# A change to a kernel

A Trainium2 kernel in raw Bass. Each change is traced through the code before it is run; then its result is given, and at the end why.

## The inputs

From the reference program:

~~~python
D_MODEL = 2048
BATCH = 1
SEQ = 256
DEPTH = 2
HEAD_DIM = 128
ATTN_WIDTH = D_MODEL // 2
N_HEADS_A = ATTN_WIDTH // HEAD_DIM
IDX_HEADS = 16
IDX_DIM = 64
INDEX_TOPK = 256
Q_BLOCK = 128
REL_BUCKETS = 32
REL_MAX_DIST = 128
CONV_CH = D_MODEL // 2
CONV_WIDTH = 31
POOL_WINDOWS = (2, 4, 8, 16)
POOL_GROUPS = len(POOL_WINDOWS)
POOL_CH = D_MODEL // POOL_GROUPS
N_GROUPS = 4
EXPERTS_PER_GROUP = 4
N_EXPERTS = N_GROUPS * EXPERTS_PER_GROUP
EXPERT_FF = D_MODEL // 4
INNER_TOPK = 2
IN_SPLITS = (ATTN_WIDTH, HEAD_DIM, HEAD_DIM, IDX_HEADS * IDX_DIM, IDX_DIM, IDX_HEADS, 2 * CONV_CH)
IN_WIDTH = sum(IN_SPLITS)
MIX_WIDTH = ATTN_WIDTH + CONV_CH
N_EVEN = (DEPTH + 1) // 2
N_ODD = DEPTH // 2
NORM_EPS = 1e-6
kernel_name = "dsa_conformer_pool_hmoe_hybrid"
_drawn_inputs = setup_inputs
def setup_inputs(seed: int = 0) -> dict:
    key = jax.random.key(seed)
    ks = jax.random.split(key, 24)
    def nrm(k, shape, scale):
        return jax.random.normal(k, shape, jnp.float32) * scale
    def gain(k, shape):
        return 1.0 + 0.05 * jax.random.normal(k, shape, jnp.float32)
    return {
        "x": nrm(ks[0], (BATCH, SEQ, D_MODEL), 1.0),
        "rel_bias": nrm(ks[1], (REL_BUCKETS, N_HEADS_A), 0.5),
        "mix_norm_e": gain(ks[2], (N_EVEN, D_MODEL)),
        "w_in_e": nrm(ks[3], (N_EVEN, D_MODEL, IN_WIDTH), D_MODEL ** -0.5),
        "q_norm_e": gain(ks[4], (N_EVEN, HEAD_DIM)),
        "k_norm_e": gain(ks[5], (N_EVEN, HEAD_DIM)),
        "conv_w_e": nrm(ks[6], (N_EVEN, CONV_WIDTH, CONV_CH), CONV_WIDTH ** -0.5),
        "conv_b_e": nrm(ks[7], (N_EVEN, CONV_CH), 0.02),
        "conv_ln_g_e": gain(ks[8], (N_EVEN, CONV_CH)),
        "conv_ln_b_e": nrm(ks[9], (N_EVEN, CONV_CH), 0.02),
        "w_out_e": nrm(ks[10], (N_EVEN, MIX_WIDTH, D_MODEL), MIX_WIDTH ** -0.5),
        "mix_norm_o": gain(ks[11], (N_ODD, D_MODEL)),
        "pool_w_o": nrm(ks[12], (N_ODD, POOL_GROUPS, POOL_CH, POOL_CH), POOL_CH ** -0.5),
        "pool_scale_o": gain(ks[13], (N_ODD, D_MODEL)),
        "ffn_norm": gain(ks[14], (DEPTH, D_MODEL)),
        "router_group_w": nrm(ks[15], (DEPTH, D_MODEL, N_GROUPS), D_MODEL ** -0.5),
        "router_group_b": nrm(ks[16], (DEPTH, N_GROUPS), 0.01),
        "router_expert_w": nrm(ks[17], (DEPTH, D_MODEL, N_EXPERTS), D_MODEL ** -0.5),
        "router_expert_b": nrm(ks[18], (DEPTH, N_EXPERTS), 0.01),
        "w_gate": nrm(ks[19], (DEPTH, N_EXPERTS, D_MODEL, EXPERT_FF), D_MODEL ** -0.5),
        "w_up": nrm(ks[20], (DEPTH, N_EXPERTS, D_MODEL, EXPERT_FF), D_MODEL ** -0.5),
        "w_down": nrm(ks[21], (DEPTH, N_EXPERTS, EXPERT_FF, D_MODEL), EXPERT_FF ** -0.5),
    }
def setup_inputs(seed=0):
    import zlib
    import numpy as np
    out = dict(_drawn_inputs(seed))
    spreads = {}
    factors = {'q_norm_e': 2.822,
     'k_norm_e': 2.755,
     'conv_ln_b_e': 3.107,
     'router_group_b': 3.613,
     'router_expert_b': 4.706}
    for name, (base, spread) in spreads.items():
        noise = np.random.default_rng([zlib.crc32(name.encode()), seed]).standard_normal(out[name].shape)
        drawn = base * np.exp(spread * noise) if base else spread * noise
        out[name] = __import__('jax').numpy.asarray(drawn.astype(out[name].dtype))
    for name, factor in factors.items():
        out[name] = (out[name] * factor).astype(out[name].dtype)
    return out
~~~

## The kernel

This version passes the check below. Parts that the changes do not touch are left out, as marked.

~~~python
from contextlib import ExitStack
import numpy as np
import concourse.bass as bass
from concourse import mybir
ALU = mybir.AluOpType
ACT = mybir.ActivationFunctionType
F32 = mybir.dt.float32
I32 = mybir.dt.int32
F32R = mybir.dt.float32r
X = mybir.AxisListType.X
P = 128
D = 2048
SEQ = 256
NT = SEQ // P
KC = D // P
HEADS, HD = 8, 128
# ... lines 17 to 36 left out
KVW = 256
IKW = 80
RING = 8
BLK = 4 * 512
HALF = BLK // 2
# ... lines 42 to 44 left out
UNITS = [(0, "g"), (0, "u"), (1, "g"), (0, "d"), (1, "u"), (2, "g"), (1, "d"), (2, "u"), (3, "g"), (2, "d"),
# ... lines 46 to 54 left out
def mixer0_jobs():
# ... lines 56 to 58 left out
    jobs += [("a1", (0, 1)), ("g1", (4, 5)), ("q0", (2, 3)), ("q1", (0, 1))]
# ... lines 60 to 62 left out
    jobs += [(f"oT{i}", (4 + i,)) for i in range(4)]
    jobs += [("wa0", (2, 3)), ("wa1", (0, 1)), ("wa2", (4, 5)), ("wa3", (6, 7)), ("mean", (2,)), ("var", (3,)), ("rstd", (2,))]
    jobs += [("wc0", (0, 1)), ("wc1", (4, 5)), ("wc2", (6, 7)), ("wc3", (0, 1))]
    return jobs
JOBS = mixer0_jobs()
# ... lines 68 to 77 stand in the diff
def indexer_heads(i):
    if i < 4:
        return 0, [8 * (i // 2) + 2 * m + i % 2 for m in range(4)]
    i -= 4
    return 1, [4 * (i // 2) + 2 * m + i % 2 for m in range(2)]
def build(nc, a):
    x_in, out = a["x"], a["out"]
    ctx = ExitStack()
    with ctx:
        def sb(name, shape, dt=F32):
            return ctx.enter_context(nc.sbuf_tensor(name, shape, dt))
        def sem(name):
            return ctx.enter_context(nc.semaphore(name))
        x_sb = sb("x_sb", [P, NT, D])
        xn = sb("xn", [P, NT * D])
        split_hi = sb("split_hi", [P, SPLITS, HALF], F32R)
        split_lo = sb("split_lo", [P, SPLITS, HALF], F32R)
        cat = sb("cat", [P, 4 * D], F32R)
        ring = sb("ring", [P, RING, BLK])
# ... lines 97 to 110 left out
        before = const_sb[:, P:2 * P]
# ... lines 112 to 126 left out
        STAGES = 3
        GAIN_AT = CC * (PAD + SEQ) + CC * SEQ
        gain, _ = cut(GAIN_AT, D)
# ... lines 130 to 143 left out
        hsq, o = cut(o, NT, HEADS)
        hms, o = cut(o, NT, HEADS)
        hrs, o = cut(o, NT, HEADS)
        smax, o = cut(o, NT, HEADS)
        ssum, o = cut(o, NT, HEADS)
        srec, o = cut(o, NT, HEADS)
        bias_sb = xn[:, NT * HEADS * HD:].rearrange("p (h s) -> p h s", h=HEADS)
        logits0 = il_relu.rearrange("p a b -> p (a b)").rearrange("p (h s) -> p h s", h=HEADS)
# ... lines 152 to 159 left out
        qn = xn[:, 0:NT * HEADS * HD].rearrange("p (t c) -> p t c", t=NT)
        qT = iqT
        pT0 = qn.rearrange("p t c -> p (t c)")[:, 0:HEADS * P]
        pT1 = iqT.rearrange("p a b -> p (a b)").rearrange("p (s c) -> p s c", s=2)
        def cat_cut(at, a, b):
# ... lines 165 to 171 stand in the diff
        y = [cat[:, (2 + i) * D:(3 + i) * D] for i in range(2)]
        scale_bc = gain
        next_gain, o2 = cut(0, D)
        mixed, o2 = cut(o2, 2, 512)
        band, _ = cut(GAIN_AT + D + STAGES * 512, NT, 4 * SEQ)
        hT32, _ = cut(0, KC, SEQ)
        stage, end = cut(GAIN_AT + D, STAGES, 512)
# ... lines 179 to 203 left out
        rel_sb = conv.rearrange("p a b -> p (a b)")[0:BUCKETS, 1024:1024 + HEADS]
        bias_row = conv.rearrange("p a b -> p (a b)")[0:HEADS, 1536:2048]
        npass_i = sb("npass_i", [P, 4], I32)
        ps = ctx.enter_context(nc.psum_tensor("ps", [P, 8, 512], F32))
# ... lines 208 to 253 left out
        oT_out = sem("oT_out")
        attn_lo = sem("attn_lo")
# ... lines 256 to 264 left out
        mixer_in = [sem(f"mixer_in{s}") for s in range(RING)]
        mixer_hi = sem("mixer_hi")
        mixer_lo = sem("mixer_lo")
        mixer_used = sem("mixer_used")
        pool_hi = sem("pool_hi")
        pool_lo = sem("pool_lo")
        normed_hi = sem("normed_hi")
        conv_hi = sem("conv_hi")
# ... lines 273 to 278 stand in the diff
        pooled_hi = sem("pooled_hi")
        pool_in = [sem(f"pool_in{s}") for s in range(NG)]
        moe = []
        for l in range(2):
            moe.append({n: sem(f"{n}_{l}") for n in (
# ... lines 284 to 287 left out
            moe[l]["in"] = [sem(f"moe_in{l}_{s}") for s in range(RING)]
# ... lines 289 to 293 left out
        def kvi_block(kq):
            def parts(slot):
                out = []
                for h in range(2):
                    rows = slice(4 * kq + 2 * h, 4 * kq + 2 * h + 2)
                    both = ring[:, slot, h * HALF:h * HALF + 2 * (KVW + IKW)].rearrange("p (k n) -> p k n", k=2)
                    out.append((both[:, :, 0:KVW], w_in[:, rows, K0:K0 + KVW]))
                    out.append((both[:, :, KVW:KVW + IKW], w_in[:, rows, IK0:IK0 + IKW]))
# ... lines 302 to 309 left out
        DIRECT0 = len(mixer_blocks)
        for half in (0, 2):
            mixer_blocks += [out_block(half + q, n) for n in range(4) for q in range(2)]
        NMIX = len(mixer_blocks)
        MOE0 = [NMIX, NMIX + ROUND + NG]
        POOL0 = NMIX + ROUND
# ... lines 316 to 321 stand in the diff
            e, kind = UNITS[j // 4]
            name, rows = {"g": ("w_gate", KC), "u": ("w_up", KC), "d": ("w_down", FC)}[kind]
            w = a[name][l].rearrange("e (p k) n -> p e (k n)", k=rows)
            return w[:, bass.ds(g * EPG + e, 1), (j % 4) * BLK:(j % 4 + 1) * BLK]
        def unit_done(eng, l, p, e, kind):
            eng.wait_ge(moe[l]["used"], p * (2 * PASS_BLOCKS) + (8 * (UNITS.index((e, kind)) + 1) + SPLITS))
        def moe_slot(l, j):
            return (MOE0[l] + j) % RING
# ... lines 330 to 335 stand in the diff
        for i in range(12):
            heads_before.append(heads_before[-1] + len(indexer_heads(i)[1]))
        def emptied(name):
            kind, i = name.rstrip("0123456789"), int(name[-1] if name[-1].isdigit() else 0)
            if name in ("il10", "il11"):
                i = int(name[2:])
            return {"a": (u_done, i + 1), "g": (th_done, i + 1), "flip": (bias_out, i + 1), "kvi": (k_scaled, 2), "iq": (iq_out, i + 1),
# ... lines 343 to 349 stand in the diff
                    .then_inc(router_in, 16)
                eng.dma_start(router_b[:, cols], a[f"router_{name}_b"][l:l + 1, :].partition_broadcast(P)) \
                    .then_inc(router_in, 16)
        block = ctx.enter_context(nc.Block())
        @block.sync
        def _(sp):
            for t in range(NT):
                sp.dma_start(x_sb[:, t, :], x_in[0, t * P:(t + 1) * P, :]).then_inc(x_loaded[t], 16)
            sp.dma_start(gain, a["mix_norm_e"].partition_broadcast(P)).then_inc(gain_in, 16)
            def small_loads():
                for dst, name in ((rel_sb, "rel_bias"), (one_hot, "one_hot")):
                    sp.dma_start(dst, a[name]).then_inc(rows_in, 16)
                row = lambda name, n: a[name][0].rearrange("(c p) -> c p", p=P)
                for at, src, n in ((V_CB, row("conv_b_e", CC), CC), (V_LG, row("conv_ln_g_e", CC), CC),
                                   (V_LB, row("conv_ln_b_e", CC), CC), (V_QN, a["q_norm_e"], 1),
                                   (V_KN, a["k_norm_e"], 1)):
                    sp.dma_start(vec_rows[at:at + n, 0, :], src).then_inc(rows_in, 16)
                taps = a["conv_w_e"][0].rearrange("w (c p) -> (w c) p", p=P)
                for h in range(2):
                    sp.dma_start(vec_rows[0:CW_HALF, 1 + h, :], taps[h * CW_HALF:(h + 1) * CW_HALF, :]).then_inc(rows_in, 16)
                load_router(sp, 0)
            for b, parts in enumerate(mixer_blocks):
                s = b % RING
# ... lines 373 to 379 stand in the diff
                sp.dma_start(ring[:, moe_slot(l, j):moe_slot(l, j) + 1, :], moe_source(l, g, j)) \
                    .then_inc(moe[l]["in"][moe_slot(l, j)], 16)
            def stream_round(l, base):
                split = moe[l]["lo"]
                with sp.Fori(0, NG - 1) as g:
                    for j in range(RING, PASS_BLOCKS):
                        sp.wait_ge(split, g * (2 * PASS_BLOCKS) + 2 * (base + j - RING + 1))
                        if UNITS[j // 4] == (0, "d") and j % 4 == 0:
                            sp.sem_inc(down_started, 1)
                        load_moe(l, g, j)
                    for j in range(RING):
                        sp.wait_ge(split, g * (2 * PASS_BLOCKS) + 2 * (base + PASS_BLOCKS + j - RING + 1))
                        load_moe(l, g + 1, j)
                for j in range(RING, PASS_BLOCKS):
                    sp.wait_ge(split, 2 * ((NG - 1) * PASS_BLOCKS + base + j - RING + 1))
                    load_moe(l, NG - 1, j)
            for l in range(2):
# ... lines 397 to 403 stand in the diff
                        sp.wait_ge(pool_lo, 2 * (owner - POOL0 + 1))
                    load_moe(l, 0, j)
                stream_round(l, 0)
                sp.wait_ge(moe[l]["route_done"], 1)
                more = sp.value_load(npass_i[0:1, 2 * l + 1:2 * l + 2], min_val=0, max_val=NG)
                with sp.If(more > 0):
                    for j in range(RING):
                        sp.wait_ge(moe[l]["lo"], 2 * (ROUND + j - RING + 1))
                        load_moe(l, 0, j)
                    stream_round(l, ROUND)
                if l == 0:
                    splits_more = more * (2 * PASS_BLOCKS)
                    for g in range(NG):
                        sp.wait_ge(moe[0]["lo"], splits_more + 2 * (ROUND - RING + g + 1))
                        sp.dma_start(ring[:, (POOL0 + g) % RING, :].rearrange("p (k n) -> p k n", k=4),
                                     a["pool_w_o"][0, g].rearrange("(k p) n -> p k n", p=P)) \
                            .then_inc(pool_in[g], 16)
                else:
                    for i in range(8):
                        t, b = i // 4, i % 4
                        sp.wait_ge(moe[1]["x_moved"], more * 8 + (8 * (NG - 1) + i + 2))
                        cols = slice(b * 512, (b + 1) * 512)
                        sp.dma_start(out[0, t * P:(t + 1) * P, cols], x_sb[:, t, cols]).then_inc(x_stored, 16)
            sp.wait_ge(x_stored, 16 * 8)
        @block.gpsimd
        def _(pool):
            def root(i):
                pool.wait_ge(sum_done, i + 1)
                nc.gpsimd.tensor_scalar(meansq[:, i], sumsq[:, i], 1.0 / D, EPS, ALU.mult, ALU.add) \
# ... lines 433 to 436 left out
            def head_root(n, dst, tmp, src, width):
                nc.gpsimd.tensor_scalar(tmp, src, 1.0 / HD, EPS, ALU.mult, ALU.add).then_inc(head_ms, 1)
# ... lines 439 to 444 left out
            for i in range(2):
                for t in range(NT):
                    pool.wait_ge(hsq_done, NT * i + t + 1)
                    heads = slice(4 * i, 4 * i + 4)
# ... lines 449 to 467 left out
        def _(act):
            def copy(out, in_, scale=1.0):
                return nc.scalar.activation(out, in_, ACT.Copy, scale=scale)
            act.dma_start(const_sb[:], a["const"]).then_inc(ident_in, 16)
            def norm(i, blocks):
                for t, b, signal, count in blocks:
                    act.wait_ge(signal, count)
                    nc.scalar.activation(xn[:, t * D + b * 512:t * D + (b + 1) * 512], x_sb[:, t, b * 512:(b + 1) * 512],
# ... lines 476 to 479 left out
            norm(0, [(t, b, x_loaded[t], 16) for t in range(NT) for b in range(4)])
            def wait_job(name):
                wait_for_job(act, name)
# ... lines 483 to 489 stand in the diff
                        act.wait_ge(mixer_used, u - SPLITS + 1)
                    copy(split_hi[:, u % SPLITS, 0:n], raw_half(b % RING, u % 2, n)).then_inc(mixer_hi, 1)
                at[0] = end
            def split_past(name, more):
                split_to(STREAM_END[name] + more)
            for q in range(8):
                t, kq = q // 4, q % 4
                act.wait_ge(xT_done, q + 1)
                copy(hT[0][:, 4 * kq:4 * kq + 4, t * P:(t + 1) * P],
                     ps[:, q, :].rearrange("p (k s) -> p k s", k=4)).then_inc(normed_hi, 1)
            def gate_tanh(i):
# ... lines 501 to 503 left out
                first = BANKS[f"g{i}"][0]
# ... lines 505 to 508 left out
            copy(vec_sb[:, 0:V_LG], ps[:, 2, 0:V_LG])
            copy(vec_sb[:, V_LG:V_QN], ps[:, 2, V_LG:V_QN], 0.5)
            copy(vec_sb[:, V_QN:V_ROWS], ps[:, 2, V_QN:V_ROWS])
            copy(cw_sb[:], ps[:, 2, 64:64 + CW_ROWS], 0.5).then_inc(vec_out, 1)
            act.wait_ge(vec_done, 2)
            copy(bias_row, ps[0:HEADS, 3, :]).then_inc(vec_out, 1)
            act.wait_ge(vec_out, 2)
            act.dma_start(bias_dram, bias_row).then_inc(bias_stored, 16)
            split_past("a0", 4)
            act.wait_ge(bias_stored, 16)
            act.dma_start(bias_up, bass.AP(tensor=bias_dram.tensor, offset=0,
                                           ap=[[1, P], [512, HEADS], [1, SEQ]])).then_inc(bias_loaded, 16)
            split_past("g0", 3)
            gate_tanh(0)
            def flipped_out(i):
                wait_job(f"flip{i}")
                copy(bias_sb[:, 4 * i:4 * i + 4, :].rearrange("p h s -> p (h s)"),
# ... lines 526 to 533 left out
            for h in range(2):
                copy(ik2[:, :, h * ID:(h + 1) * ID], ps[:, 6:8, KVW:KVW + ID])
            copy(iw_sb, ps[:, 6:8, KVW + ID:KVW + IKW], IH ** -0.5 * ID ** -0.5).then_inc(kvi_out, 1)
# ... lines 537 to 540 left out
            split_past("kvi", 7)
            wait_job("kT")
            copy(kT, ps[:, 0, 0:SEQ], vec_sb[:, V_KN:V_KN + 1])
            copy(ikT, ps[:, 0, SEQ:2 * SEQ]).then_inc(kT_out, 1)
            def iq_copy(i):
                wait_job(f"iq{i}")
                first = BANKS[f"iq{i}"][0]
                copy(iqT[:, 4 * i:4 * i + 4, :].rearrange("p c s -> p (c s)"),
                     ps[:, first:first + 2, :].rearrange("p b n -> p (b n)")).then_inc(iq_out, 1)
            split_past("iq0", 2)
            iq_copy(0)
            split_past("iq1", 2)
            iq_copy(1)
            for i in range(12):
                split_past("iq1", 4 + i)
# ... lines 556 to 558 left out
                nc.scalar.activation(il_relu[:, i % 2, :], ps[:, BANKS[f"il{i}"][0], :], ACT.Relu).then_inc(relu_done, 1)
            split_past("g1", 3)
            gate_tanh(1)
            def q_squares(i):
                wait_job(f"q{i}")
                for t in range(NT):
                    nc.scalar.activation(qn[:, t, 512 * i:512 * i + 512], ps[:, BANKS[f"q{i}"][t], :], ACT.Square).then_inc(qsq_done, 1)
            def q_out(i):
                t, hq = i // 2, i % 2
                wait_job(f"qT{i}")
                copy(qT[:, 4 * hq:4 * hq + 4, t * P:(t + 1) * P],
                     ps[:, BANKS[f"qT{i}"][0], :].rearrange("p (h s) -> p h s", h=4),
# ... lines 571 to 577 stand in the diff
            for t, lg in enumerate((logits0, bias_sb)):
                act.wait_ge(logit_step, 5 + 3 * t)
                for h in range(HEADS):
# ... lines 581 to 583 left out
            for t, lg in enumerate((logits0, bias_sb)):
                act.wait_ge(prob_step, t + 1)
                for h in range(HEADS):
                    last = copy(lg[:, h, :], lg[:, h, :], srec[:, t, h:h + 1])
                last.then_inc(prob_done, 1)
            for i in range(6):
# ... lines 590 to 607 stand in the diff
            for j in range(4):
                act.wait_ge(ln_step, 5 + j)
                for c in (2 * j, 2 * j + 1):
# ... lines 611 to 620 left out
            split_to(STREAM_END["wc3"])
            def moe_act(l):
# ... lines 623 to 629 left out
                for q in range(0, 8, 2):
                    t, kq = q // 4, q % 4
                    act.wait_ge(xT_done, 8 * (1 + l) + q + 1)
                    copy(hT32[:, 4 * kq:4 * kq + 4, t * P:(t + 1) * P], ps[:, q, :].rearrange("p (k s) -> p k s", k=4)) \
                        .then_inc(xT_out, 1)
                def split(p, first, last):
                    for u in range(first, last):
                        if u % 2 == 0:
                            act.wait_ge(m["in"][moe_slot(l, u // 2)],
                                        p * (16 * PASS_BLOCKS // RING) + 16 * (u // 2 // RING + 1))
                        act.wait_ge(m["used"], p * (2 * PASS_BLOCKS) + (u + 1))
                        copy(split_hi[:, u % SPLITS, :], raw_half(moe_slot(l, u // 2), u % 2)).then_inc(m["hi"], 1)
# ... lines 642 to 657 left out
                def y_hi():
                    for b in range(4):
                        copy(y[0][:, b * 512:(b + 1) * 512], ps[:, BANK_Y + b, :]).then_inc(m["y_hi"], 1)
                def one_pass(p, first_pass=False):
                    def turned(e):
                        act.wait_ge(m["actT_done"], p * EPG + (e + 1))
                        copy(actT[0], ps[:, BANK_T, :].rearrange("p (k s) -> p k s", k=FC)).then_inc(m["actT_hi"], 1)
# ... lines 665 to 671 left out
                    for u in range(4, 19):
                        split(p, u, u + 1)
                        if not first_pass and u - 3 in SCATTER_AT:
# ... lines 675 to 680 left out
                            copy(stage[:, i % STAGES, :], ps[:, BANK_Y + i % 4, :]).then_inc(m["staged"], 1)
# ... lines 682 to 685 left out
                    copy(comb_slot, ps[:, BANK_T, NT * P:NT * P + EPG]).then_inc(m["misc_out"], 1)
# ... lines 687 to 714 left out
            for u in range(2 * NG):
                if u == SPLITS:
                    for i in range(8):
                        act.wait_ge(dT_done, i + 1)
                        copy(dT[0][:, 2 * i:2 * i + 2, :], ps[:, i, :].rearrange("p (c s) -> p c s", c=2)).then_inc(pooled_hi, 1)
# ... lines 720 to 723 left out
                copy(split_hi[:, u % SPLITS, :], raw_half((POOL0 + u // 2) % RING, u % 2)).then_inc(pool_hi, 1)
            moe_act(1)
        @block.vector
        def _(dve):
# ... lines 728 to 736 left out
            def norm(i, permuted):
# ... lines 738 to 744 left out
                for n in range(4):
                    t, h = (n // 2, n % 2) if permuted else (n % 2, n // 2)
                    dst, src, by = xn[:, t * D:(t + 1) * D], x_sb[:, t, :], next_gain if i == 3 else gain
                    if permuted:
                        half = slice(8 * h, 8 * h + 8)
                        dst = dst.rearrange("p (k j) -> p k j", k=KC)[:, half, :]
                        src, by = [z.rearrange("p (j k) -> p k j", k=KC)[:, half, :] for z in (src, by)]
                    else:
                        half = slice(h * D // 2, (h + 1) * D // 2)
                        dst, src, by = dst[:, half], src[:, half], by[:, half]
                    stt(out=dst, in0=src, scalar=rstd[:, i, t:t + 1], in1=by, op0=ALU.mult, op1=ALU.mult).then_inc(xn_done, 1)
            def low(dst, full, hi):
                return tt(dst, full, hi.bitcast(F32), ALU.subtract)
            def split_channels():
                for q in range(8):
                    t, kq = q // 4, q % 4
                    at = (slice(None), slice(4 * kq, 4 * kq + 4), slice(t * P, (t + 1) * P))
                    dve.wait_ge(normed_hi, q + 1)
                    low(hT[1][at], ps[:, q, :].rearrange("p (k s) -> p k s", k=4), hT[0][at]).then_inc(xT_out, 1)
# ... lines 764 to 776 left out
            def convolve(more):
                end = min(at[1] + more, taps_open[0])
                for n in range(at[1], end):
                    c, w = conv_ops[n]
                    tap = cw_sb[:, w * CC + c:w * CC + c + 1]
                    if w == 0:
                        ts(conv[:, c, :], uT[:, c, 0:SEQ], tap, vec_sb[:, V_CB + c:V_CB + c + 1], ALU.mult, ALU.add) \
                            .then_inc(conv_step, 1)
                    else:
                        dve.wait_ge(conv_step, n - 1)
                        stt(out=conv[:, c, :], in0=uT[:, c, w:w + SEQ], scalar=tap, in1=conv[:, c, :],
                            op0=ALU.mult, op1=ALU.add).then_inc(conv_step, 1)
# ... lines 789 to 795 stand in the diff
                    convolve(taps)
                at[0] = end
            def split_past(name, more, taps=0):
                split_to(STREAM_END[name] + more, taps)
            def gated_input(i):
                wait_job(f"a{i}")
                dve.wait_ge(th_done, i + 1)
                first = BANKS[f"a{i}"][0]
# ... lines 804 to 808 left out
            def normalise_q(i):
# ... lines 810 to 814 left out
                convolve(2)
                for t in range(NT):
                    dve.wait_ge(head_rs, 2 + NT * i + t)
                    r = hrs[:, t, 4 * i:4 * i + 4].unsqueeze(2).to_broadcast([P, 4, HD])
                    tt(qn[:, t, 512 * i:512 * i + 512].rearrange("p (h d) -> p h d", h=4),
                       ps[:, BANKS[f"q{i}"][t], :].rearrange("p (h d) -> p h d", h=4), r, ALU.mult).then_inc(qn_done, 1)
            nc.vector.memset(uT[:, :, 0:PAD], 0.0)
            split_past("g0", 3)
            dve.wait_ge(vec_out, 1)
            gated_input(0)
            split_past("kvi", 3, 2)
# ... lines 826 to 848 left out
            for r in range(TOPK // 8):
                split_past("g1", r)
                if r == 4:
                    gated_input(1)
                for t in range(NT):
                    S = (t + 1) * P
                    src = picked if r else score
                    if r:
                        dve.wait_ge(topk_step, n - 2)
                    nc.vector.max(top8[:, t, :], src[:, t, 0:S]).then_inc(topk_step, 1)
                    n += 1
                    dve.wait_ge(topk_step, n)
                    nc.vector.match_replace(picked[:, t, 0:S], top8[:, t, :], src[:, t, 0:S], TAKEN).then_inc(topk_step, 1)
                    n += 1
            split_past("q0", 0)
# ... lines 864 to 872 left out
            split_past("q0", 1)
            dve.wait_ge(topk_step, n + 4)
            dve.wait_ge(bias_out, 2)
            for t, (dst, src) in enumerate(((logits0, bias_sb[:, :, P:SEQ]), (bias_sb, bias_sb))):
                S = (t + 1) * P
                tt(dst, src, picked[:, t, 0:S].unsqueeze(1).to_broadcast([P, HEADS, S]), ALU.add).then_inc(logit_step, 1)
                dve.wait_ge(logit_step, t + 1)
            split_past("q0", 3)
# ... lines 881 to 887 stand in the diff
                wait_job(f"lg{t}")
                first, end = BANKS[f"lg{t}"][0], BANKS[f"lg{t}"][-1] + 1
                src = ps[:, first:end, :].rearrange("p b n -> p (b n)")
                stt(out=flat, in0=src, scalar=HD ** -0.5, in1=flat, op0=ALU.mult, op1=ALU.add).then_inc(logit_step, 1)
# ... lines 892 to 894 left out
                ts(smax[:, t, :], hms[:, t, :], -1.0, None, ALU.mult).then_inc(logit_step, 1)
            for t in range(NT):
                convolve(8)
# ... lines 898 to 910 stand in the diff
            def add_job(name):
                wait_job(name)
# ... lines 913 to 921 stand in the diff
            dve.wait_ge(ln_step, 1)
# ... lines 923 to 929 stand in the diff
            for t in range(NT):
                ts(rstd_diag[:, t, :], ident, rstd_conv[:, t:t + 1], None, ALU.mult).then_inc(diag_done, 1)
            add_job("wa3")
            def scale_conv(j):
# ... lines 934 to 936 left out
                tt(two, two, ps[:, BANKS["rstd"][0], 0:SEQ].unsqueeze(1).to_broadcast([P, 2, SEQ]), ALU.mult).then_inc(ln_step, 1)
# ... lines 938 to 942 left out
            def lo_of_conv(j):
                dve.wait_ge(conv_hi, j + 1)
                two = slice(2 * j, 2 * j + 2)
                low(convT[1][:, two, :], conv[:, two, :], convT[0][:, two, :]).then_inc(conv_lo, 1)
# ... lines 947 to 958 left out
            for n in range(4):
                split_past(f"wc{n}", min(2, 4 * (3 - n)))
                if n == 0:
                    dve.wait_ge(x_added, 8)
                add_job(f"wc{n}")
            def moe_dve(l):
# ... lines 965 to 989 left out
                src = ps[:, 2, 0:64].rearrange("p (t c) -> p t c", t=NT)[:, :, 0:20]
# ... lines 991 to 1044 left out
                def slots_lo(p, q):
                    dve.wait_ge(m["slots_hi"], p * 4 + (q + 1))
                    part = (slice(None), slice(4 * q, 4 * q + 4))
                    low(hgT[1][part], ps[:, GATHER_BANK[q], :].rearrange("p (k s) -> p k s", k=4), hgT[0][part]) \
                        .then_inc(m["gather_out"], 1)
                def y_lo(p, b):
                    dve.wait_ge(m["y_hi"], p * 4 + (b + 1))
                    cols = slice(b * 512, (b + 1) * 512)
                    low(y[1][:, cols], ps[:, BANK_Y + b, :], y[0][:, cols]).then_inc(m["y_lo"], 1)
# ... lines 1054 to 1060 left out
                def one_pass(p, first_pass=False):
# ... lines 1062 to 1073 left out
                    def turned_lo(e):
                        dve.wait_ge(m["actT_hi"], p * EPG + (e + 1))
                        low(actT[1], ps[:, BANK_T, :].rearrange("p (k s) -> p k s", k=FC), actT[0]).then_inc(m["actT_out"], 1)
# ... lines 1077 to 1143 left out
        def _(pe):
            mm = nc.tensor.matmul
# ... lines 1146 to 1149 left out
            def turn_vectors():
# ... lines 1151 to 1155 left out
                mm(ps[0:HEADS, 3, :], rel_sb, one_hot, start=True, stop=True).then_inc(vec_done, 1)
# ... lines 1157 to 1165 left out
            def start_job(name):
                for b in BANKS[name]:
                    if (owner := owner_before(name, b)) is not None:
                        signal, count = emptied(owner)
                        pe.wait_ge(signal, count)
# ... lines 1171 to 1179 left out
            def next_unit(k, n, off=0):
                pe.wait_ge(mixer_lo, stream[0] + 1)
# ... lines 1182 to 1186 left out
            def channels_job(name, between=lambda q: None):
                start_job(name)
                for q in range(8):
                    between(q)
                    w = next_unit(2, 512)
                    for k in range(2):
                        first, end = q == 0 and k == 0, q == 7 and k == 1
                        for c in range(4):
                            last = product(ps[:, BANKS[name][c // 2], (c % 2) * SEQ:(c % 2 + 1) * SEQ],
                                           pick_parts(w, ALL, k, slice(c * P, (c + 1) * P)), pick_parts(hT, ALL, 2 * q + k),
                                           first and c % 2 == 0, end, skip_group_check=True)
                    last.then_inc(mixer_used, 1)
            def tokens_job(name, between=lambda q: None):
                start_job(name)
                for q in range(8):
                    between(q)
                    w = next_unit(2, 512)
                    for k in range(2):
                        for t, b in enumerate(BANKS[name]):
                            last = product(ps[:, b, :], pick_parts(hT, ALL, 2 * q + k, slice(t * P, (t + 1) * P)),
                                           pick_parts(w, ALL, k), q == 0 and k == 0, q == 7 and k == 1)
                    last.then_inc(mixer_used, 1)
            def kvi_job(between):
                start_job("kvi")
                for q in range(8):
                    between(q)
                    w = next_unit(2, KVW + IKW)
                    for k in range(2):
                        for t, b in enumerate(BANKS["kvi"]):
                            last = product(ps[:, b, 0:KVW + IKW], pick_parts(hT, ALL, 2 * q + k, slice(t * P, (t + 1) * P)),
                                           pick_parts(w, ALL, k), q == 0 and k == 0, q == 7 and k == 1)
                    last.then_inc(mixer_used, 1)
            def out_job(name, parts, between=lambda q: None):
                start_job(name)
                for q in range(4):
                    between(q)
                    w = next_unit(2, 512)
                    for k in range(2):
                        for t, b in enumerate(BANKS[name]):
# ... lines 1226 to 1231 stand in the diff
                for t in range(NT):
                    turn(ps[:, 0, t * P:(t + 1) * P], k_sb[:, t, :])
                for t in range(NT):
                    last = turn(ps[:, 0, SEQ + t * P:SEQ + (t + 1) * P], ik2[:, t, :])
                last.then_inc(job_done, 1)
            def flip_bias(i):
# ... lines 1238 to 1240 left out
                for c in range(2):
                    heads = slice(4 * i + 2 * c, 4 * i + 2 * c + 2)
                    last = mm(ps[:, 2 + c, :], upside, bias_up[:, heads, :].rearrange("p h s -> p (h s)"), start=True, stop=True)
                last.then_inc(job_done, 1)
            def indexer(i):
# ... lines 1246 to 1248 left out
                for m, h in enumerate(heads):
                    rows = slice((h % 2) * ID, (h % 2 + 1) * ID)
                    last = mm(ps[:, BANKS[f"il{i}"][0], m * S:(m + 1) * S], iqT[rows, h // 2, t * P:(t + 1) * P],
                              ikT[rows, 0:S], start=True, stop=True)
                last.then_inc(job_done, 1)
            def turn_q(i):
                start_job(f"qT{i}")
                t, hq = i // 2, i % 2
                pe.wait_ge(qn_done, 2 * hq + t + 1)
                for h in range(4):
                    last = turn(ps[:, BANKS[f"qT{i}"][0], h * P:(h + 1) * P], qn[:, t, (4 * hq + h) * HD:(4 * hq + h + 1) * HD])
                last.then_inc(job_done, 1)
            def logits(t):
# ... lines 1262 to 1265 left out
                for h in range(HEADS):
# ... lines 1267 to 1269 left out
            def turn_probs(i):
                start_job(f"pT{i}")
                t, st, hq = (0, 0, i) if i < 2 else (1, (i - 2) // 2, i % 2)
# ... lines 1273 to 1277 left out
            def attend(i):
                start_job(f"oT{i}")
                t, hq = i // 2, i % 2
# ... lines 1281 to 1319 left out
            def beside_wa3(q):
# ... lines 1321 to 1332 left out
            tokens_job("q1")
            for i in range(4):
                turn_q(i)
            for t in range(NT):
                logits(t)
            for i in range(6):
# ... lines 1339 to 1348 stand in the diff
                pe.wait_ge(squared, h + 1)
                squares_sum(h)
            start_job("rstd")
            pe.wait_ge(diag_done, NT)
            for t in range(NT):
                last = mm(ps[:, BANKS["rstd"][0], t * P:(t + 1) * P], ones[:], rstd_diag[:, t, :], start=True, stop=True)
            last.then_inc(job_done, 1)
            out_job("wc0", convT, lambda q: pe.wait_ge(conv_lo, q + 1))
            for n in range(1, 4):
                out_job(f"wc{n}", convT)
            def moe_pe(l):
# ... lines 1360 to 1363 left out
                for t in range(NT):
                    for k in range(KC):
                        last = mm(ps[:, 2, 32 * t:32 * t + 20], hT32[:, k, t * P:(t + 1) * P], router_w[:, k, :],
# ... lines 1367 to 1369 left out
                mm(ps[:, BANK_T, 0:NG], before, oneh[:, 0, :], start=True, stop=True)
                mm(ps[:, BANK_T, 8:8 + NG], ones[:], oneh[:, 0, :], start=True, stop=False)
                mm(ps[:, BANK_T, 8:8 + NG], before, oneh[:, 1, :], start=False, stop=True)
                mm(ps[:, BANK_T, 16:16 + NG], ones[:], oneh[:, 0, :], start=True, stop=False)
                mm(ps[:, BANK_T, 16:16 + NG], ones[:], oneh[:, 1, :], start=False, stop=True).then_inc(m["rank_done"], 1)
                def gather(p, quads=range(4)):
                    pe.wait_ge(m["pick_ready"], p + 1)
                    for q in quads:
                        if q >= 2:
                            pe.wait_ge(m["gather_out"], p * 4 + (q - 1))
                        for k in range(4 * q, 4 * q + 4):
                            for t in range(NT):
                                last = mm(ps[:, GATHER_BANK[q], (k % 4) * P:(k % 4 + 1) * P],
                                          xn[:, t * D + k * P:t * D + (k + 1) * P], pick[:, t, :],
# ... lines 1384 to 1463 left out
            for c in range(KC):
                if c % 8 == 0:
                    pe.wait_ge(xn_done, 4 * 2 + 2 * (c // 8) + 2)
                bank, off, g = c // 2, (c % 2) * SEQ, c // 4
# ... lines 1468 to 1487 left out
    before = (i[:, None] < i[None, :]).astype(np.float32)
# ... lines 1489 to 1518 left out
~~~

## The check

Each version is built for the chip and then run in the instruction-level simulator with its race detector on. The run must end, and the outputs must be finite and agree with the reference within bounds. A version can fail by a data race, a semaphore race, a deadlock, NaN or inf, wrong values, a read of memory that it has not written, or a refusal by the build. The simulator fills memory that was never written with NaN and refuses most reads of bytes that still belong to an earlier tile.

## Change 1, to the kernel above

~~~diff
--- before.py
+++ after.py
@@ -68,10 +68,11 @@
 JOB_AT = {name: i for i, (name, _) in enumerate(JOBS)}
 BANKS = dict(JOBS)
 STREAM = [(name, 8) for name in ("a0", "g0", "kvi", "iq0", "iq1", "a1", "g1", "q0", "q1")]
-STREAM += [(f"wa{n}", 4) for n in range(4)] + [(f"wc{n}", 4) for n in range(4)]
+STREAM += [(f"wc{n}", 4) for n in range(4)]
+DIRECT = [f"wa{n}" for n in range(4)]
 STREAM_END = {name: sum(k for _, k in STREAM[:i + 1]) for i, (name, _) in enumerate(STREAM)}
 def job_number(name):
-    return sum(n not in STREAM_END for n, _ in JOBS[:JOB_AT[name] + 1])
+    return sum(n not in STREAM_END and n not in DIRECT for n, _ in JOBS[:JOB_AT[name] + 1])
 def owner_before(name, bank):
     before = [n for n, banks in JOBS[:JOB_AT[name]] if bank in banks]
     return before[-1] if before else None
@@ -165,7 +166,7 @@
             return [cat[:, at + i * a * b:at + (i + 1) * a * b].rearrange("p (a b) -> p a b", b=b) for i in range(2)]
         hT = cat_cut(0, KC, SEQ)
         convT = cat_cut(0, CC, SEQ)
-        attnT = cat_cut(2 * D, HEADS, SEQ)
+        attnT = xn[:, NT * HEADS * HD:].rearrange("p (h s) -> p h s", h=HEADS)
         dT = cat_cut(0, KC, SEQ)
         hgT = cat_cut(0, KC, P)
         actT = cat_cut(2 * D, FC, P)
@@ -273,6 +274,7 @@
         conv_lo = sem("conv_lo")
         ident_in = sem("ident_in")
         gain_in = sem("gain_in")
+        direct_used = sem("direct_used")
         diag_done = sem("diag_done")
         gained = sem("gained")
         squared = sem("squared")
@@ -316,6 +318,14 @@
         kvi_at = range(8, 12)
         def mixer_landed(b):
             return 16 * sum(4 if c in kvi_at else 1 for c in range(b % RING, b + 1, RING))
+        DIRECT_BLOCKS = range(DIRECT0, DIRECT0 + 8)
+        def split_block(u):
+            return u // 2 if u // 2 < DIRECT0 else u // 2 + len(DIRECT_BLOCKS)
+        def wait_block_free(eng, b):
+            if b in DIRECT_BLOCKS:
+                eng.wait_ge(direct_used, b - DIRECT0 + 1)
+            else:
+                eng.wait_ge(mixer_lo, 2 * (b + 1 - (len(DIRECT_BLOCKS) if b > DIRECT0 else 0)))
         def raw_half(slot, half, n=HALF):
             return ring[:, slot, half * HALF:half * HALF + n]
         def moe_source(l, g, j):
@@ -330,6 +340,8 @@
         def wait_for_job(eng, name):
             if name in STREAM_END:
                 eng.wait_ge(mixer_used, STREAM_END[name])
+            elif name in DIRECT:
+                eng.wait_ge(direct_used, 2 * DIRECT.index(name) + 2)
             else:
                 eng.wait_ge(job_done, job_number(name))
         heads_before = [0]
@@ -343,7 +355,7 @@
                     "kT": (kT_out, 1), "il": (relu_done, i + 1), "q": (qn_done, 2 * i + 2), "qT": (qT_out, i + 1),
                     "lg": (logit_step, 3 + 3 * i), "mean": (ln_step, 1), "var": (ln_step, 4), "rstd": (ln_step, 8),
                     "wa": (x_added, 2 * i + 2), "wc": (x_added, 2 * i + 10), "pT": (pT_out, i + 1),
-                    "oT": (attn_lo, i + 1)}[kind]
+                    "oT": (oT_out, i + 1)}[kind]
         def load_router(eng, l):
             for cols, name in ((slice(0, NG), "group"), (slice(NG, 20), "expert")):
                 eng.dma_start(router_w[:, :, cols], a[f"router_{name}_w"][l].rearrange("(p k) g -> p k g", k=KC)) \
@@ -373,7 +385,7 @@
                 if b == RING // 2:
                     small_loads()
                 if b >= RING:
-                    sp.wait_ge(mixer_lo, 2 * (b - RING + 1))
+                    wait_block_free(sp, b - RING)
                 for dst, src in parts(s):
                     sp.dma_start(dst, src).then_inc(mixer_in[s], 16)
             def load_moe(l, g, j):
@@ -397,7 +409,7 @@
                 for j in range(RING):
                     owner = MOE0[l] + j - RING
                     if l == 0:
-                        sp.wait_ge(mixer_lo, 2 * (owner + 1))
+                        wait_block_free(sp, owner)
                     elif owner < POOL0:
                         sp.wait_ge(moe[0]["lo"], splits_more + 2 * (owner - MOE0[0] + 1))
                     else:
@@ -483,7 +495,7 @@
             at = [0]
             def split_to(end):
                 for u in range(at[0], end):
-                    b, n = u // 2, 2 * (KVW + IKW) if u // 2 in kvi_at else HALF
+                    b, n = split_block(u), 2 * (KVW + IKW) if u // 2 in kvi_at else HALF
                     if u % 2 == 0:
                         act.wait_ge(mixer_in[b % RING], mixer_landed(b))
                     if u >= SPLITS:
@@ -571,7 +583,7 @@
                      vec_sb[:, V_QN:V_QN + 1]).then_inc(qT_out, 1)
             split_past("q0", 2)
             q_squares(0)
-            split_past("q1", 2)
+            split_past("q1", 0)
             q_squares(1)
             for i in range(4):
                 q_out(i)
@@ -590,18 +602,16 @@
                 wait_job(f"pT{i}")
                 dst = pT0[:, i * 512:(i + 1) * 512] if i < 2 else pT1[:, (i - 2) // 2, (i % 2) * 512:(i % 2) * 512 + 512]
                 copy(dst, ps[:, BANKS[f"pT{i}"][0], :]).then_inc(pT_out, 1)
-            split_past("q1", 4)
             for i in range(4):
                 t, hq = i // 2, i % 2
                 wait_job(f"oT{i}")
-                copy(attnT[0][:, 4 * hq:4 * hq + 4, t * P:(t + 1) * P],
+                copy(attnT[:, 4 * hq:4 * hq + 4, t * P:(t + 1) * P],
                      ps[:, BANKS[f"oT{i}"][0], :].rearrange("p (h s) -> p h s", h=4)).then_inc(oT_out, 1)
-            split_past("wa3", 0)
             for h in range(2):
                 act.wait_ge(ln_step, 2 + h)
                 half = slice(4 * h, 4 * h + 4)
                 nc.scalar.activation(vsq[:, half, :], conv[:, half, :], ACT.Square).then_inc(squared, 1)
-            split_past("wa3", 4)
+            split_past("q1", 4)
             def hi_of_conv(j):
                 act.wait_ge(conv_done, j + 1)
                 copy(convT[0][:, 2 * j:2 * j + 2, :], conv[:, 2 * j:2 * j + 2, :]).then_inc(conv_hi, 1)
@@ -789,7 +799,7 @@
                 at[1] = end
             def split_to(end, taps=0):
                 for u in range(at[0], end):
-                    b, n = u // 2, 2 * (KVW + IKW) if u // 2 in kvi_at else HALF
+                    b, n = split_block(u), 2 * (KVW + IKW) if u // 2 in kvi_at else HALF
                     dve.wait_ge(mixer_hi, u + 1)
                     low(split_lo[:, u % SPLITS, 0:n], raw_half(b % RING, u % 2, n), split_hi[:, u % SPLITS, 0:n]) \
                         .then_inc(mixer_lo, 1)
@@ -881,7 +891,6 @@
             normalise_q(0)
             split_past("q1", 0, 3)
             normalise_q(1)
-            split_past("q1", 2, 2)
             flat0 = logits0.rearrange("p h s -> p (h s)")
             flat1 = bias_sb.rearrange("p h s -> p (h s)")
             for t, (flat, lg) in enumerate(((flat0, logits0), (flat1, bias_sb))):
@@ -898,13 +907,6 @@
                 dve.wait_ge(exp_done, t + 1)
                 nc.vector.reciprocal(srec[:, t, :], ssum[:, t, :]).then_inc(prob_step, 1)
             convolve(20)
-            split_past("q1", 4, 2)
-            for i in range(4):
-                t, hq = i // 2, i % 2
-                part = (slice(None), slice(4 * hq, 4 * hq + 4), slice(t * P, (t + 1) * P))
-                dve.wait_ge(oT_out, i + 1)
-                low(attnT[1][part], ps[:, BANKS[f"oT{i}"][0], :].rearrange("p (h s) -> p h s", h=4), attnT[0][part]) \
-                    .then_inc(attn_lo, 1)
             def add_x(n, t, bank):
                 cols = x_sb[:, t, n * 512:(n + 1) * 512]
                 tt(cols, ps[:, bank, :], cols, ALU.add).then_inc(x_added, 1)
@@ -913,9 +915,8 @@
                 for t, bank in enumerate(BANKS[name]):
                     add_x(int(name[-1]), t, bank)
             for n in range(3):
-                split_past(f"wa{n}", 2, 6)
+                convolve(36)
                 add_job(f"wa{n}")
-            split_past("wa3", 0, 6)
             convolve(CONV_TAPS)
             wait_job("mean")
             ts(mean_sb, ps[:, BANKS["mean"][0], 0:SEQ], 1.0 / CCH, None, ALU.mult).then_inc(ln_step, 1)
@@ -923,7 +924,7 @@
             for h in range(2):
                 half = conv[:, 4 * h:4 * h + 4, :]
                 tt(half, half, mean_sb.unsqueeze(1).to_broadcast([P, 4, SEQ]), ALU.subtract).then_inc(ln_step, 1)
-            split_past("wa3", 4)
+            split_past("q1", 4)
             wait_job("var")
             ts(rvar, ps[:, BANKS["var"][0], 0:NT], 1.0 / CCH, EPS, ALU.mult, ALU.add).then_inc(ln_step, 1)
             dve.wait_ge(ln_pool, 1)
@@ -1226,6 +1227,20 @@
                             last = product(ps[:, b, :], pick_parts(parts, ALL, 2 * q + k, slice(t * P, (t + 1) * P)),
                                            pick_parts(w, ALL, k), q == 0 and k == 0, q == 3 and k == 1)
                     last.then_inc(mixer_used, 1)
+            def direct_job(name, src, between=lambda q: None):
+                start_job(name)
+                for q in range(4):
+                    between(q)
+                    b = DIRECT0 + 2 * int(name[-1]) + q // 2
+                    if q % 2 == 0:
+                        pe.wait_ge(mixer_in[b % RING], mixer_landed(b))
+                    w = raw_half(b % RING, q % 2).rearrange("p (k n) -> p k n", k=2)
+                    for k in range(2):
+                        for t, bank in enumerate(BANKS[name]):
+                            last = mm(ps[:, bank, :], src[:, 2 * q + k, t * P:(t + 1) * P], w[:, k, :],
+                                      start=q == 0 and k == 0, stop=q == 3 and k == 1)
+                    if q % 2:
+                        last.then_inc(direct_used, 1)
             def turn_k():
                 start_job("kT")
                 pe.wait_ge(k_scaled, 2)
@@ -1339,10 +1354,10 @@
                 turn_probs(i)
             for i in range(4):
                 attend(i)
-            pe.wait_ge(attn_lo, 4)
+            pe.wait_ge(oT_out, 4)
             for n in range(3):
-                out_job(f"wa{n}", attnT)
-            out_job("wa3", attnT, beside_wa3)
+                direct_job(f"wa{n}", attnT)
+            direct_job("wa3", attnT, beside_wa3)
             pe.wait_ge(conv_step, CONV_TAPS)
             channel_sum("mean", conv, 1)
             for h in range(2):
~~~

### Trace

1. The diff, in order.
- STREAM drops wa0..wa3; new list DIRECT; `job_number` skips both.
- `attnT` moves from a split pair in `cat` to one F32 view of `xn`, columns 2048 to 4095.
- New semaphore `direct_used`; new helpers `split_block` and `wait_block_free`.
- `wait_for_job` gains a DIRECT branch; `emptied` for oT becomes `oT_out`.
- Two SP waits on slot reuse go through `wait_block_free`.
- ACT and DVE map units to blocks by `split_block`; look-ahead splits move; the `attnT` low parts are removed; the convolve portions change.
- PE gains `direct_job`, waits `oT_out` 4 and runs wa0..wa3 from raw ring blocks.

2. Unit numbering. STREAM_END is now a0 8, g0 16, kvi 24, iq0 32, iq1 40, a1 48, g1 56, q0 64, q1 72, wc0 76, wc3 88. Nine jobs of eight half-blocks fill blocks 0 to 35, and `kvi_at = range(8, 12)` agrees with units 16 to 23, so DIRECT0 is 36. Wa blocks are 36 to 43, wc blocks 44 to 51, and NMIX is 52. `split_block(71)` is 35, `split_block(72)` is 36+8 = 44, `split_block(87)` is 43+8 = 51. The kvi size test still uses `u // 2`, and no later unit yields 8 to 11. The mapping holds.

3. Is a slot refilled too early or never? `wait_block_free`: b=28 gives mixer_lo 58; b=35 gives 72; b=36 gives direct_used 1; b=43 gives 8; b=44 gives 2*(45-8) = 74, units 72 and 73; b=51 gives 88. Block 44 therefore waits direct_used 1 and block 51 waits 8. For MoE layer 0, owner runs 44 to 51 and waits mixer_lo 74 to 88. Each count is reachable and is the count of the last reader: DVE's `low` follows ACT's read through `mixer_hi`.

4. Direct reads of the ring. PE waits `mixer_in[b % RING]` at `mixer_landed(b)` at each even q. For b=36, slot 4, the sum covers blocks 4, 12, 20, 28, 36, which is 80. The next increment on that semaphore is block 44, whose load waits direct_used 1, so no other DMA can fill the count. Earlier loads in the slot were each freed through a count that follows their own landing. One semaphore per slot is what the Trainium skill's DMA page asks for in-flight transfers.

5. Are the weight rows right? `out_block(half + q, n) for n ... for q` puts job n in blocks 36+2n and 37+2n. `direct_job` q = 0,1 use halves 0,1 of the first block, q = 2,3 the second, with channels 2q+k. That is the order in which the old unit stream consumed them. `raw_half` has 1024 columns, viewed as 2 by 512. Both operands are F32, output is 512 columns of one bank, and start and stop fall once per bank. Legal; full F32 replaces the split product, so accuracy is no concern.

6. Counts of `direct_used`. The increment sits on `last` at q=1 and q=3, two per job, eight in all. `wait_for_job` asks 2, 4, 6, 8. The Trainium skill's tensor engine page states that matmuls start and complete in program order, so the last matmul's increment covers the whole block. `job_number` skipped wa before through STREAM_END and now through DIRECT, so job_done counts stay.

7. Does `attnT` overwrite live data? Its bytes are `bias_sb`, which holds the t=1 logits and probabilities. Readers are the transposes pT2 to pT5. ACT writes `attnT` after `wait_job("oT0")`, and PE issues every `turn_probs(i)` before `attend(0)`; job_done at oT0's number implies all six are complete. DVE's last use precedes exp and the probabilities. pT0 occupies xn columns 0 to 1023, pT1 lies in iqT; neither meets 2048 to 4095.

8. Is `attnT` overwritten before wa3 reads it? ACT's vsq waits ln_step 2, which follows `wait_job("mean")` on DVE; PE finishes mean after wa3. Wherever vsq and the later norm scratch lie, they come after wa3 in PE order. The next norm's exact wait lines are left out. Between pT5 and mean the printed writers are conv, x_sb, pT copies, ring DMAs and `attnT` itself. PE reads only after `pe.wait_ge(oT_out, 4)`, and the four copies cover heads 0 to 7 and both token tiles. No unwritten byte remains.

9. PSUM banks. wa2 takes banks 4 and 5 and wa3 banks 6 and 7, owners oT0 to oT3; `emptied` now gives oT_out i+1, incremented by the ACT copy that reads the bank. DVE no longer reads the oT results in those banks, so the attn_lo wait has no remaining purpose in the printed lines. wa0 and wa1 use `start_job` as before. `mean` waits x_added 2, posted by `add_x` on wa0.

10. Could the shifted splits deadlock? ACT: q0+2 = 66, q_squares(0), 72, q_squares(1). DVE: 67, normalise_q(0), 72, normalise_q(1). DVE's 67 needs ACT past q_squares(0), which waits mixer_used 64, needing mixer_lo 64, already done. For units 67 to 71 the three engines advance one unit at a time. q1's banks 0 and 1 belonged to a1, freed at `gated_input(1)`. The TOPK line is left out; `split_past("g1", r)` is untouched, its end is measured from the same 56, and `split_past("q0", 0)` follows.

11. Later part. ACT waits oT0 to oT3 and writes `attnT`; no wc split precedes it, so block 44's dependence on direct_used 1 cannot block it. DVE does convolve(36) and `add_job` three times, then convolve(CONV_TAPS), then waits mean. PE's wa jobs need only the ring, oT_out and x_added. The body of `beside_wa3` is left out; DVE finishes all taps without needing wa3, so a wait there on conv_step would be met. DVE's `split_past("q1", 4)` needs mixer_hi 76; ACT reaches it after ln_step 3, which DVE has posted. Unit 75 needs mixer_used 76-SPLITS, the same distance as the former wa3+4. Is four still the look-ahead before wc0? Yes: STREAM_END["wc0"] is 76, the end that ACT and DVE both hold.

12. Convolution. `convolve` clamps at `taps_open` and each op waits conv_step itself, so larger portions alter timing only, and `convolve(CONV_TAPS)` finishes the rest before mean. convT overlays hT at cat 0; q1 is complete by then. `next_unit` for wc0 waits mixer_lo 73, as `direct_job` does not advance `stream`.

13. Weighing. Every traced count and ownership closes. The riskiest new access is ACT's write of `attnT` over `bias_sb`, closed by `wait_job(f"oT{i}")` behind the transposes in PE order. What remains open is a left-out line that might still wait attn_lo or touch those columns of xn. A pass is forecast.

Verdict before the run: it passes the check (chance of passing: 89 in 100).

### Result

The version passed the check. It also gave the right result on a Trainium2 chip.

## Why change 1 passed

A near version deadlocked:

~~~text
DeadlockException: Deadlock detected!
simulate(): machine quiescent with 20 timeline(s) still parked — deadlock:
  core 0 I-161: parked on SemWait { wait: SyncWait { sync_type: semaphore, id: 173, ant_name: Some("direct_used"), wait_mode: sem_ge_imm, wait_value: Some(1), wait_reg: None }, receive_overhead_ns: 0 }
  core 0 I-1873: parked on SemWait { wait: SyncWait { sync_type: semaphore, id: 146, ant_name: Some("ln_step"), wait_mode: sem_ge_imm, wait_value: Some(4), wait_reg: None }, receive_overhead_ns: 35 }
[cut]
~~~

From that version to this one:

~~~diff
--- before.py
+++ after.py
@@ -603,5 +603,4 @@
                 dst = pT0[:, i * 512:(i + 1) * 512] if i < 2 else pT1[:, (i - 2) // 2, (i % 2) * 512:(i % 2) * 512 + 512]
                 copy(dst, ps[:, BANKS[f"pT{i}"][0], :]).then_inc(pT_out, 1)
-            split_past("q1", 4)
             for i in range(4):
                 t, hq = i // 2, i % 2
@@ -613,4 +612,5 @@
                 half = slice(4 * h, 4 * h + 4)
                 nc.scalar.activation(vsq[:, half, :], conv[:, half, :], ACT.Square).then_inc(squared, 1)
+            split_past("q1", 4)
             def hi_of_conv(j):
                 act.wait_ge(conv_done, j + 1)
@@ -925,4 +925,5 @@
                 half = conv[:, 4 * h:4 * h + 4, :]
                 tt(half, half, mean_sb.unsqueeze(1).to_broadcast([P, 4, SEQ]), ALU.subtract).then_inc(ln_step, 1)
+            split_past("q1", 4)
             wait_job("var")
             ts(rvar, ps[:, BANKS["var"][0], 0:NT], 1.0 / CCH, EPS, ALU.mult, ALU.add).then_inc(ln_step, 1)
~~~

The easiest place to break is ACT's order around the oT copies. After the change units 72 to 75 belong to wc0, and `split_block(72)` is 44. Block 44 reuses the slot of block 36, so SP first meets `eng.wait_ge(direct_used, b - DIRECT0 + 1)` with value 1. Only wa0 on PE posts that, behind `pe.wait_ge(oT_out, 4)`.

This version lets ACT make all four oT copies, then the squares, and only then `split_past("q1", 4)`. No wc split stands before `oT_out`.

The near version had `split_past("q1", 4)` before the oT loop. ACT would wait for block 44's DMA, SP for `direct_used` 1, PE for `oT_out` 4, and that for ACT: a cycle. I-161, parked on `direct_used` with value 1, matches SP's wait. I-1873, parked on `ln_step` 4, is likely downstream, since `ln_step` cannot advance past the stalled wa jobs; the message does not name its engine.

The same ACT line was safe in the kernel before: units 72 to 75 were then wa0's blocks from 36 on, whose slots were freed by `mixer_lo` counts (58 for block 36), not by PE's attention output. The rule comes from the code: in-order waits must not close a loop.

The trace in hindsight. The forecast was right. Step 11 decided it: "no wc split precedes it, so block 44's dependence on direct_used 1 cannot block it" is exactly the edge that the near version closes into a cycle. Steps 2 and 3 supply its numbers (block 44, `direct_used` 1) and recount correctly. In steps 11 and 12 two sentences are false, though neither touches the forecast. Step 11 says that the wa jobs need only the ring, `oT_out` and `x_added`, which leaves out `pT_out`: in JOBS no wa job takes a bank that an earlier wa or wc job held, so their own `start_job` waits are on the earlier owners of banks 0 to 3 (pT2 to pT5) and on oT0 to oT3. Step 12 says that each convolution op waits `conv_step`, but the printed `w == 0` branch, which does not read `conv`, has no such wait. Steps 8, 10, 11 and 13 leave doubts on left-out lines: the later norm, the TOPK count, `beside_wa3`, and a possible leftover `attn_lo` wait. The pass settles these for the simulator, and the correct chip result agrees. Step 13 ranked the write of `attnT` over `bias_sb` as riskiest; its closure holds, though the near run shows the split order as the place that actually broke.

To carry over. When a change lets an engine read ring slots directly and frees them by that engine's progress, check that every look-ahead split needing a refilled slot is issued after the work which lets that engine start.
